# A change to a kernel

A Trainium2 kernel in raw Bass. Each change is traced through the code before it is run; then its result is given, and at the end why.

## The inputs

From the reference program:

~~~python
D_MODEL = 1024
BATCH = 1
SEQ = 256
DEPTH = 2
DEC_BATCH = 8
DEC_SEQ = 4
PAST_LEN = 2048
PAGE_SIZE = 128
N_AB_LAYERS = (DEPTH + 1) // 2
N_C_LAYERS = DEPTH // 2
H_A = 8
N_A = 64
C_A = H_A * N_A
W_LORA = 64
A_LORA = 64
G_LORA = 128
A_SHIFT_COLS = 3 * C_A + W_LORA + A_LORA + G_LORA
RWKV_GN_EPS = 64e-5
H_B = 4
DK_B = 128
DV_B = 128
C_B = H_B * DV_B
RET_CHUNK = 128
ROPE_THETA = 10000.0
RET_GN_EPS = 1e-5
AB_COLS = A_SHIFT_COLS + 2 * H_B * DK_B + 2 * C_B
H_C = 8
DK_C = 128
DV_C = 128
C_C = H_C * DV_C
CONV_W = 4
GDN_CHUNK = 64
N_QKV_C = 2 * H_C * DK_C + C_C
C_COLS = N_QKV_C + 2 * H_C + C_C
D_FF = 2816
LN_EPS = 1e-5
DEEPNORM_ALPHA = (2 * DEPTH) ** 0.25
DEEPNORM_BETA = (8 * DEPTH) ** -0.25
kernel_name = 'rwkv7_retnet_gdn_macaron_deepnorm_step'
~~~

The reference program's inputs, by name, type and shape:

~~~text
x_prompt: float32 [1, 256, 1024]
x_sample: float32 [8, 4, 1024]
state_rwkv_shift: float32 [1, 8, 1792]
state_rwkv: float32 [1, 8, 8, 64, 64]
state_ret: float32 [1, 8, 4, 128, 128]
state_gdn_conv: float32 [1, 8, 3, 3072]
state_gdn: float32 [1, 8, 8, 128, 128]
ln_g: float32 [2, 3, 1024]
ln_b: float32 [2, 3, 1024]
ffn_w_gate: float32 [2, 2, 1024, 2816]
ffn_w_up: float32 [2, 2, 1024, 2816]
ffn_w_down: float32 [2, 2, 2816, 1024]
ab_w_in: float32 [1, 1024, 3840]
ab_w_out: float32 [1, 1024, 1024]
rwkv_mu: float32 [1, 1792]
rwkv_w0: float32 [1, 512]
rwkv_w2: float32 [1, 64, 512]
rwkv_a0: float32 [1, 512]
rwkv_a2: float32 [1, 64, 512]
rwkv_g2: float32 [1, 128, 512]
rwkv_k_k: float32 [1, 512]
rwkv_k_a: float32 [1, 512]
rwkv_r_k: float32 [1, 8, 64]
rwkv_gn_g: float32 [1, 512]
rwkv_gn_b: float32 [1, 512]
ret_gn_g: float32 [1, 512]
ret_gn_b: float32 [1, 512]
gdn_w_in: float32 [1, 1024, 4112]
gdn_conv_w: float32 [1, 4, 3072]
gdn_A_log: float32 [1, 8]
gdn_dt_bias: float32 [1, 8]
gdn_norm_g: float32 [1, 128]
gdn_w_out: float32 [1, 1024, 1024]
~~~

## The kernel

This version passes the check below. Parts that the changes do not touch are left out, as marked.

~~~python
from contextlib import ExitStack
import numpy as np
import concourse.bass as bass
from concourse import mybir
F32 = mybir.dt.float32
F32R = mybir.dt.float32r
ALU = mybir.AluOpType
ACT = mybir.ActivationFunctionType
P = 128
D = 1024
DT = D // P
SEQ, DB, DS = 256, 8, 4
NS = DB * DS
# ... lines 14 to 16 left out
ALPHA = 4.0 ** 0.25
# ... lines 18 to 24 left out
QKV = 24
PADW = 3 + SEQ + DB * 7
# ... lines 27 to 31 left out
RAW, SPL = 4, 2
STAGES = []
for _f, _m in ((0, None), (None, "ab"), (1, None), (2, None), (None, "gdn"), (3, None)):
    if _f is not None:
        STAGES += [(f"up{_f}", "up", 2 * FT), (f"down{_f}", "down", 2 * DT)]
    elif _m == "ab":
        STAGES += [("za", "za", ZA), ("zb", "zb", ZB), ("abo", "abo", DT)]
# ... lines 39 to 45 stand in the diff
def layout_constants():
    s = np.arange(P)[:, None]
    t = np.arange(P)[None, :]
    f = np.float32
    allc, ab, gd = {}, {}, {}
    allc["ident"] = np.eye(P)
    allc["ones"] = np.ones((P, P))
# ... lines 53 to 67 left out
    first = np.zeros(T, bool)
    first[0:SEQ:CH] = True
    first[SEQ::DS] = True
    allc["scan"] = np.tile(np.where(first, 0.0, 1.0)[None], (P, 1))
    allc["selb"] = (s // DS == np.arange(DB)[None, :])
    allc["seqs"] = (s % NS // DS == np.arange(DB)[None, :])
# ... lines 74 to 80 left out
    half = np.linspace(0.0, 1.0, 64, dtype=f)
    inv = (f(1.0) / (f(10000.0) ** half)).astype(f)
    pos = np.concatenate([np.arange(SEQ), np.tile(2048 + np.arange(DS), DB)]).astype(f)
# ... lines 84 to 98 left out
    for group in (allc, ab, gd):
        at, parts = 0, []
        for k, v in group.items():
# ... lines 102 to 104 left out
            parts.append(a)
        arrays.append(np.ascontiguousarray(np.concatenate(parts, 1)))
# ... lines 107 to 120 left out
def plan_jobs():
# ... lines 122 to 143 left out
    jobs.extend(("sS", t) for t in range(4))
# ... lines 145 to 159 left out
    jobs.append(("dvn", 3))
# ... lines 161 to 166 left out
    for ck in range(4):
        if ck > 0:
            jobs.append(("dKS", ck))
        jobs.extend([[], [], [("dsU", 1)], [("dsT", 1)]][ck])
        jobs.extend(("dU", ck, e) for e in range(2))
        jobs.append(("dnrm", ck - 1) if ck else ("dsT", 0))
        jobs.extend(("dKV", ck, e) for e in range(2))
        jobs.extend([[("dsX", 1)], [], [("dsO", 1)], [("dnrm", 4)]][ck])
    jobs.append(("dnrm", 3))
# ... lines 176 to 194 left out
TABLE, UNITS, _ = stage_table()
# ... lines 196 to 211 left out
PHASE_STAGES["ab0"] = ["za", "zb", "abo"]
PHASE_STAGES["gdn0"] = ["ba", "qk", "v", "zg", "gdo"]
NORM_STAGE = {0: "down0", 1: "abo", 2: "down1", 3: "down2", 4: "gdo", 5: "down3"}
# ... lines 215 to 220 left out
A_Z, A_KT, A_BATCH = 0, 0, 1152
A_A, A_CUM, A_EIN, A_EE = 4736, 5888, 7040, 8192
A_LD, A_KK, A_TB, A_GATE = 9344, 10496, 11648, 12800
A_NAT, A_XK, A_GT, A_H, A_S, A_PC, A_LC, A_SH = 13952, 18560, 21632, 22656, 23680, 24704, 24752, 24880
# ... lines 225 to 227 left out
G_C, G_ZG, G_RAW, G_ACC, G_CIN = 0, 6912, 9216, 16776, 17400
G_COUT, G_L2, G_SQ = 18000, 19200, 23808
G_BATCH, G_PAD, G_XV, G_XK, G_KD, G_SMALL = 9216, 15360, 17664, 19712, 21760, 23808
def delta_kernel(nc, a):
    ctx = ExitStack()
    with ctx:
# ... lines 234 to 236 left out
        def sem(name):
            if name not in _sems:
                _sems[name] = ctx.enter_context(nc.semaphore(name))
            return _sems[name]
# ... lines 241 to 296 left out
        def stage_read(eng, stage):
            kind, n, u0, use = TABLE[stage]
            for b in range(4):
                mine = sum(1 for k in range(n) if k % 4 == b and (kind != "down" or k % 2 == 0))
                if mine:
                    eng.wait_ge(bank_free[b], use[b] + mine)
# ... lines 303 to 305 left out
        def low_parts(eng, ops, version, first, src):
            for d in range(first, DT, 2):
                eng.wait_ge(x_hi, DT * version + d + 1)
                ops.tensor_tensor(xlo[:, d, :], src(d), xhi[:, d, :].bitcast(F32), ALU.subtract
                                  ).then_inc(x_lo[first], 1)
        def bc(ap, dim, n):
            v = ap.unsqueeze(dim)
            shape = list(v.shape)
            shape[dim] = n
            return v.to_broadcast(shape)
        def units(eng, n, body, peel=False, loop=True):
            loops = max((n - 2) // 4, 0) if loop else 0
            first = 1 if peel and loops else 0
# ... lines 319 to 331 left out
        a_nat = m(A_NAT, 3, 3, 512)
# ... lines 333 to 345 left out
        s_x, s_u = (m(A_SX + 512 * i, 8, 64, rows=slice(0, NS)) for i in range(2))
        s_vb, s_ub = (m(A_BATCH + 4096 * i, 8, DB, 64, rows=slice(0, NS)) for i in range(2))
        g2w2 = mixc[:, CONST_AB.shape[1]:CONST_AB.shape[1] + 1024]
        NROW = slice(0, NS)
# ... lines 350 to 353 left out
        def mask4(name, w, rows=slice(0, P)):
            return bc(C(name, rows)[:, 0:w], 1, 4)
        def half(c):
            return slice(CH * c, CH * c + CH)
        def chunk(j, c):
            return slice(P * j + CH * c, P * j + CH * c + CH)
        def wide8(name):
            return bc(C(name), 1, 8)
# ... lines 362 to 364 left out
        b_s0 = m(B_S0, 4, DB, P)
        b_vn, b_kz = m(B_VN, 3, 4, P), m(B_KZ, 3, 4, P)
        b_at = m(B_AT, 2, 4, P)
        b_sat = m(B_SAT, 4, NS, rows=NROW)
        b_s = m(B_S, 2, 4, P)
        b_ot, b_qx = m(B_OT, 4, T), m(B_QX, 4, T)
        b_vb = m(B_VB, 4, DB, P, rows=NROW)
        a_rs = m(A_GT, 4, T)
        b_rt = r[:].rearrange("p (d t) -> p d t", d=8)
        def ab_tensor(pe, env):
            start, stage = env["start"], env["stage"]
            def fin(ins, key):
                ins.then_inc(filled[bank_of(key)], 1)
# ... lines 378 to 397 left out
            def keep_busy(n):
                for _ in range(n):
                    pe.matmul(gemm[0][:, 0:SEQ], C("mean"), xsum[:, 0:SEQ], start=True, stop=True)
            stage("za", 1, behind)
            wait_count(pe, bank_free[0], TABLE["zb"][3][0])
# ... lines 403 to 406 left out
            for mt in NAT_ORDER:
                if mt == 0:
                    keep_busy(11)
# ... lines 410 to 412 left out
                elif mt == 1:
                    keep_busy(7)
# ... lines 415 to 425 left out
            for j in range(2):
                for q in range(2):
                    banks = [start(("gram", j, e, q)) for e in range(2)]
                    for tl in range(2):
                        t = 2 * q + tl
                        for x_, src in enumerate((a_kk, a_kt)):
                            for c in range(2):
                                ck, at = chunk(j, c), tl * 256 + x_ * P
                                mms = [pe.matmul(banks[e][half(c), at:at + P], src[half(e), t, ck],
# ... lines 435 to 437 left out
            for j in range(2):
                banks = [start(("MV", j, c)) for c in range(2)]
                if j == 0:
                    keep_busy(5)
                pe.wait_ge(*out(("nat", j, 0)))
                pe.wait_ge(*out(("gram", j, 1, 1)))
                for hd in range(HA):
                    w = slice(hd * CH, hd * CH + CH)
                    mms = [pe.matmul(banks[c][half(c), w], AT[j][half(c), hd, 128:192], a_nat[half(c), j, 0, w],
# ... lines 447 to 450 left out
            for j in range(2):
# ... lines 452 to 454 left out
                for g in range(2):
                    banks = [start(("UW", j, c, g)) for c in range(2)]
                    for hl in range(4):
                        hd = 4 * g + hl
                        mms = [pe.matmul(banks[c][half(c), hl * P:hl * P + P], TT[j][half(c), hd, :],
# ... lines 460 to 466 left out
                banks = [start(("OH", j, c)) for c in range(2)]
                for hd in range(HA):
                    t, po = halves(hd)
                    w, o = slice(hd * CH, hd * CH + CH), slice(t * CH, t * CH + CH)
                    for first in (True, False):
                        for c in range(2):
                            lhs = a_nat[half(c), j, 0, w] if first else a_xk[half(c), j, hd, 0:64]
                            pe.matmul(banks[c][po, o], lhs, AT[j][half(c), hd, 192:256] if first else
                                      AT[j][half(c), hd, 64:128], start=first, stop=not first)
                for hd in range(HA):
                    t, po = halves(hd)
                    w, o = slice(hd * CH, hd * CH + CH), slice(256 + t * CH, 256 + t * CH + CH)
                    for first in (True, False):
                        mms = [pe.matmul(banks[c][po, o], a_nat[half(c), j, 1 if first else 2, w],
                                         a_nat[half(c), j, 0, w] if first else a_xk[half(c), j, hd, 0:64],
                                         start=first, stop=not first) for c in range(2)]
                for c in range(2):
                    fin(mms[c], ("OH", j, c))
                banks = [start(("QG", j, c)) for c in range(2)]
                for hd in range(HA):
                    t, po = halves(hd)
                    w = slice(hd * CH, hd * CH + CH)
                    for at, rhs in ((0, [AT[j][half(c), hd, 64:128] for c in range(2)]),
                                    (256, [a_nat[half(c), j, 2, w] for c in range(2)])):
                        mms = [pe.matmul(banks[c][po, at + t * CH:at + t * CH + CH], a_xk[half(c), j, hd, 64:128],
# ... lines 492 to 496 left out
            for c in range(1, 4):
                banks = [start(("chain", c, e)) for e in range(2)]
# ... lines 499 to 504 left out
                for t in range(4):
                    mms = [pe.matmul(banks[e][half(e), t * 64:(t + 1) * 64], a_gt[half(e), t, c, :],
# ... lines 507 to 509 left out
                keep_busy(2)
            for e in range(2):
                pe.wait_ge(*out(("chain", 3, e)))
            for q in range(2):
                banks = [start(("OS", q, e)) for e in range(2)]
                for t in (2 * q, 2 * q + 1):
                    for c in range(1, 4):
                        o = (t % 2) * SEQ + c * 64
                        mms = [pe.matmul(banks[e][half(e), o:o + 64], state(c, t, half(e)),
# ... lines 519 to 523 left out
            banks = [start(("sgram", e)) for e in range(2)]
            for t in range(4):
                for at, src in ((0, a_kk), (64, a_kt)):
                    mms = [pe.matmul(banks[e][NROW, t * P + at:t * P + at + 64], src[half(e), t, J2],
# ... lines 528 to 530 left out
            keep_busy(3)
# ... lines 532 to 534 left out
            for h in range(HA):
                mm = pe.matmul(bank[NROW, h * 64:(h + 1) * 64], s_at[:, h, 64:96],
                               a_nat[NROW, 2, 0, h * 64:(h + 1) * 64], start=True, stop=True)
# ... lines 538 to 541 left out
            for h in range(HA):
                mm = pe.matmul(bank[NROW, h * NS:(h + 1) * NS], s_a[:, h, :], s_t[:, h, :], start=True, stop=True)
            fin(mm, ("sY", 0))
            banks = [start(("sP", e)) for e in range(2)]
            pe.wait_ge(sem("rwkv_in"), 16)
            for t in range(4):
                for b in range(DB):
                    o, at = (t * DB + b) * 8, SEQ + DS * b
                    mms = [pe.matmul(banks[e][half(e), o:o + 8], a_s0[half(e), t, b, :],
# ... lines 551 to 555 left out
            for h in range(HA):
                mm = pe.matmul(bank[NROW, h * NS:(h + 1) * NS], s_y[:, h, :], s_tt[:, h, :], start=True, stop=True)
# ... lines 558 to 561 left out
            for t in range(4):
                mm = pe.transpose(bank[NROW, t * P:(t + 1) * P], s_xt[:, t, :], C("ident"))
# ... lines 564 to 567 left out
            for h in range(HA):
                mm = pe.matmul(bank[NROW, h * 64:(h + 1) * 64], s_tt[:, h, :], s_x[:, h, :], start=True, stop=True)
            fin(mm, ("sU", 0))
            bank = start(("sO", 0))
            pe.wait_ge(*out(("sU", 0)))
            for t in range(4):
                for first in (True, False):
                    for e in range(2):
                        h = 2 * t + e
                        lhs, at = (a_nat[NROW, 2, 0, h * 64:(h + 1) * 64], 96) if first else (s_u[:, h, :], 32)
# ... lines 578 to 593 stand in the diff
                for t in range(4):
                    bank = start((key, t))
                    fin(pe.matmul(bank[:, 0:T], C("blk"), src[:, t, :], start=True, stop=True), (key, t))
            def by_token(key, t0, j):
                bank = start((key, j))
                for h in range(4):
                    mm = pe.transpose(bank[0:P if j < 2 else NS, h * P:(h + 1) * P], b_z[:, t0 + h, tok(j)], C("ident"))
                fin(mm, (key, j))
            def scores(j):
                rows, cols = (slice(0, P), P) if j < 2 else (NROW, NS)
# ... lines 604 to 609 left out
            def from_state(h):
                bank = start(("rQ", h))
                for b in range(DB):
# ... lines 613 to 615 left out
            zb_use = TABLE["zb"][3]
# ... lines 617 to 649 left out
            stage("zb", 1, behind_zb)
# ... lines 651 to 663 left out
            def ret_out(h):
# ... lines 665 to 668 left out
                fin(pe.matmul(bank[:, SEQ:T], b_vn[NROW, 2, h, :], b_sat[:, h, :], start=True, stop=True), ("rO", h))
# ... lines 670 to 689 left out
            def behind_abo(k):
# ... lines 691 to 693 left out
                if k < 4:
                    for q in range(2):
                        bank = start(("rsS", k, q))
                        fin(pe.matmul(bank[:, 0:512], b_kz[NROW, 2, k, :], b_vb[:, k, 4 * q:4 * q + 4, :],
                                      start=True, stop=True), ("rsS", k, q))
            stage("abo", 2, behind_abo)
        def invert_tensor(pe, start, fin, tag, tm, tt, ym, am):
            for l in range(1, LEVELS):
                last = l == LEVELS - 1
                for j in range(2):
                    banks = [start(("Y", tag, j, c, l)) for c in range(2)]
# ... lines 705 to 710 left out
                    for h in range(8):
                        mms = [pe.matmul(banks[c][half(c), h * CH:h * CH + CH], am[j][half(c), h, :],
# ... lines 713 to 716 left out
                for j in range(2):
                    banks = [start((name, tag, j, c, l)) for c in range(2)]
# ... lines 719 to 723 left out
                    for h in range(8):
                        mms = [pe.matmul(banks[c][half(c), h * CH:h * CH + CH], lhs[j][half(c), h, :],
# ... lines 726 to 728 left out
        def ab_scalar(act, env):
# ... lines 730 to 734 left out
            def rows_in(i, j, u0, use):
# ... lines 736 to 768 left out
            env["stage"]("za", rows_in)
# ... lines 770 to 773 left out
            for mt in NAT_ORDER[:3]:
                for j in range(3):
# ... lines 776 to 780 left out
                    else:
                        copy(key, a_nat[0:w, j, mt, :], jb(key)[0:w])
# ... lines 783 to 800 left out
            for key, dst, n, sc in ((("sMV", 0), s_x, 512, 1.0), (("sY", 0), s_y, 256, 1.0)):
                act.wait_ge(*full(key))
                copy(key, dst, jb(key, n)[NROW].rearrange("p (h t) -> p h t", h=8), sc)
            for e in range(2):
                key = ("sP", e)
                act.wait_ge(*full(key))
                src = jb(key, 256)[half(e)].rearrange("p (t b x s) -> p t b x s", t=4, b=DB, x=2)
                nc.scalar.activation(s_xt[half(e), :, :].rearrange("p t (b s) -> p t b s", b=DB), src[:, :, :, 0, :],
                                     ACT.Copy)
                copy(key, a_ld[half(e), :, SEQ:T].rearrange("p t (b s) -> p t b s", b=DB), src[:, :, :, 1, :])
            key = ("sU", 0)
            act.wait_ge(*full(key))
            copy(key, s_u, jb(key)[NROW].rearrange("p (h t) -> p h t", h=8), -1.0)
            act.wait_ge(*out(("gnm", 3)))
            nc.scalar.activation(m(A_KK, 1152), m(A_LD, 1152), ACT.Square).then_inc(sem("gn_sq"), 1)
            def between_zb(i, j, u0, use):
# ... lines 817 to 839 left out
            env["stage"]("zb", between_zb)
# ... lines 841 to 869 left out
            env["stage"]("abo", env["idle"])
# ... lines 871 to 878 left out
        def ab_vector(dve, env):
# ... lines 880 to 885 left out
            def shift(i, j, u0, use):
                k = 4 * i + j
                t = ZA_ORDER[k]
                dve.wait_ge(bank_free[j], use[j] + i + 1)
# ... lines 890 to 919 left out
                elif k == 10:
# ... lines 921 to 925 left out
                    V.tensor_tensor(es, cs[:, :, :, DS - 1:DS].to_broadcast([P, 4, DB, DS]), cs,
# ... lines 927 to 934 left out
            env["stage"]("za", shift)
# ... lines 936 to 950 left out
            for j in range(3):
# ... lines 952 to 954 left out
                read(V.tensor_copy(a_nat[0:w, j, 2, :], jb(key)[0:w]), key)
            dve.wait_ge(sem("operands"), 1)
            for j in range(2):
                for q in range(2):
                    for e in range(2):
                        key = ("gram", j, e, q)
                        dve.wait_ge(*full(key))
                        read(V.tensor_tensor(AT[j][:, 4 * q + e:4 * q + e + 3:2, :],
                                             jb(key).rearrange("p (h c) -> p h c", h=2), bc(C("upc"), 1, 2),
# ... lines 964 to 1006 left out
            for e in range(2):
# ... lines 1008 to 1010 left out
                src = jb(key)[NROW].rearrange("p (h x c) -> p h x c", h=4, x=2)
                for xx in range(2):
                    ins = V.tensor_tensor(o[:, :, xx, :], src[:, :, xx, :], mask4("up4", 64, NROW), ALU.mult)
# ... lines 1014 to 1016 left out
            link(V.tensor_tensor(s_tt, lt, bc(C("lev0", NROW)[:, 0:NS], 1, 8), ALU.mult))
            link(V.tensor_tensor(s_tt, bc(C("ident", NROW)[:, 0:NS], 1, 8), s_tt, ALU.subtract))
            V.transpose(m(A_SAT + 1024, 256, rows=NROW), m(A_SAT + 1280, 256, rows=NROW)).then_inc(sem("s_t0"), 1)
            key = ("sXT", 0)
            dve.wait_ge(*full(key))
            read(V.tensor_tensor(s_tt, s_tt, jb(key, 256)[NROW].rearrange("p (h t) -> p h t", h=8),
                                 ALU.subtract), key)
            dve.wait_ge(*out(("sMV", 0)))
            key = ("sX", 0)
            dve.wait_ge(*full(key))
            read(V.tensor_tensor(s_x, s_x, jb(key)[NROW].rearrange("p (h v) -> p h v", h=8), ALU.add), key)
            dve.wait_ge(*out(("sU", 0)))
            selb = C("selb", NROW)
            V.tensor_tensor(s_ub, bc(s_u, 2, DB), bc(bc(selb, 1, 8), 3, 64), ALU.mult).then_inc(sem("s_vb"), 1)
            for e in range(2):
                dve.wait_ge(*out(("sP", e)))
            key = ("sO", 0)
            dve.wait_ge(*full(key))
            read(V.tensor_tensor(a_ld[:, :, SEQ:T], jb(key, P).rearrange("p (t c) -> p t c", t=4), a_ld[:, :, SEQ:T],
                                 ALU.add), key)
            for t in range(4):
                key = ("sS", t)
                dve.wait_ge(*full(key))
                dve.wait_ge(sem("s0_faded"), t + 1)
# ... lines 1041 to 1050 left out
            def between_zb(i, j, u0, use):
# ... lines 1052 to 1081 left out
                elif k in (12, 13):
                    for q in ((0,) if k == 12 else (1, 2)):
# ... lines 1084 to 1086 left out
                        read(V.scalar_tensor_tensor(out=b_kz[w, q, :, :], in0=jb(key)[w].rearrange(
                            "p (h k) -> p h k", h=4), scalar=QSCALE, in1=bc(C("zeta" if q < 2 else "zeta4", w), 2, P),
# ... lines 1089 to 1091 left out
            def decayed(j):
                if j < 2:
                    key, dst, src, dec = ("ratt", j), b_at[:, j, :, :], jb(("ratt", j)), C("rdec")
                else:
                    key = ("rsatt", 0)
                    dst, src, dec = b_sat, jb(key, P)[NROW], C("rdec4", NROW)
# ... lines 1098 to 1102 left out
            env["stage"]("zb", between_zb)
# ... lines 1104 to 1136 left out
            low_parts(dve, V, 2, 0, lambda d: a_gate[:, d, :] if d < 4 else b_ot[:, d - 4, :])
            to_residual = env["residual"](ALPHA, "out")
            def between_abo(i, j, u0, use):
                k = 4 * i + j
                to_residual(i, j, u0, use)
# ... lines 1142 to 1150 left out
            env["stage"]("abo", between_abo)
# ... lines 1152 to 1167 left out
        def ab_pool(pool, env):
            link = env["link"]
            G = nc.gpsimd
            pool.dma_start(a_sh, a["shift_in"]).then_inc(sem("shift_in"), 16)
            G.memset(a_zp[:, :, 0:1], 0.0)
            pool.wait_ge(sem("shift_in"), 16)
            G.tensor_copy(a_zp[:, :, 1 + SEQ:ZPW].rearrange("p t (b s) -> p t b s", s=5)[:, :, :, 0], a_sh
                          ).then_inc(sem("shift_pad"), 1)
            at = PCOLS["ka"][0]
            link(G.tensor_scalar(a_km, par[:, at:at + 4], 1.0, None, ALU.subtract))
            pool.wait_ge(*out(("lora_a", 3)))
            for t in range(4):
                ins = G.tensor_scalar(a_k1[:, t, :], a_a[:, t, :], pc("ka", t), a_km[:, t:t + 1], ALU.mult,
# ... lines 1181 to 1183 left out
            G.tensor_tensor(a_z[:, 4:8, :], a_k1, a_z[:, 4:8, :], ALU.mult).then_inc(sem("k_scaled"), 1)
            pool.wait_ge(sem("k_scaled"), 1)
            pool.wait_ge(sem("shifted"), 10)
            link(G.tensor_tensor(a_rk, a_z[:, 0:4, :], a_z[:, 4:8, :], ALU.mult))
            for t in range(4):
                ins = G.tensor_scalar(a_rk[:, t, :], a_rk[:, t, :], pc("rk", t), None, ALU.mult)
            ins.then_inc(sem("rk"), 1)
            pool.wait_ge(sem("ein"), 1)
            G.tensor_tensor(kr[:, :, 1, :], a_z[:, 0:4, :], a_ein, ALU.mult).then_inc(sem("rp"), 1)
            stage_read(pool, "za")
            G.tensor_copy(a_lc, a_zp[:, :, SEQ:ZPW:5]).then_inc(sem("last_rows"), 1)
# ... lines 1195 to 1198 left out
            G.tensor_tensor(m(A_A, 1152), m(A_A, 1152), m(A_EE, 1152), ALU.mult).then_inc(sem("operands_pool"), 1)
            pool.wait_ge(sem("operands"), 1)
            G.tensor_tensor(a_gt, bc(bc(C("id64"), 1, 4), 1, 4), bc(a_pc[:, :, 0:4], 3, 64), ALU.mult
# ... lines 1202 to 1208 left out
            vn = a_nat[NROW, 2, 0, :].rearrange("p (h v) -> p h v", h=8)
            pool.wait_ge(*out(("nat", 2, 0)))
            G.tensor_tensor(s_vb, bc(vn, 2, DB), bc(bc(C("selb", NROW), 1, 8), 3, 64),
                            ALU.mult).then_inc(sem("s_vb"), 1)
# ... lines 1213 to 1215 left out
            G.tensor_tensor(s_a, lt, bc(C("lev1", NROW)[:, 0:NS], 1, 8), ALU.mult).then_inc(sem("s_masked"), 1)
# ... lines 1217 to 1221 left out
            for t in range(4):
                G.tensor_tensor(a_s0[:, t, :, :], a_s0[:, t, :, :], bc(a_pc[:, t, 4:12], 2, 64), ALU.mult
                                ).then_inc(sem("s0_faded"), 1)
            for t in range(4):
                pool.wait_ge(*out(("sS", t)))
# ... lines 1227 to 1229 left out
            for t in range(8):
                pool.wait_ge(*full(("rot", t)))
                G.tensor_tensor(b_z[:, t, :], b_z[:, t, :], C("cos"), ALU.mult).then_inc(sem("cosine"), 1)
            pool.wait_ge(sem("gn_done"), 4)
            G.tensor_tensor(m(A_GATE, 1152), m(A_LD, 1152), m(A_GATE, 1152), ALU.mult).then_inc(sem("y_rwkv"), 1)
            pool.wait_ge(sem("stored"), 48)
            pool.wait_ge(*out(("rvn", 2)))
            for h in range(4):
                ins = G.tensor_tensor(b_vb[:, h, :, :], bc(b_vn[NROW, 2, h, :], 1, DB), bc(C("selb", NROW), 2, P),
# ... lines 1239 to 1242 left out
            low_parts(pool, G, 2, 1, lambda d: a_gate[:, d, :] if d < 4 else b_ot[:, d - 4, :])
# ... lines 1244 to 1257 left out
        g_c = m(G_C, QKV, T)
# ... lines 1259 to 1302 left out
        def gdn_tensor(pe, env):
            start, stage = env["start"], env["stage"]
            def fin(ins, key):
                ins.then_inc(filled[bank_of(key)], 1)
# ... lines 1307 to 1403 left out
            def updates(y):
                banks = [start(("dsS", 1, y, h)) for h in range(4)]
# ... lines 1406 to 1423 left out
            for l in range(1, LEVELS):
                for j in range(2):
                    banks = [start(("Y", "d", j, e, l)) for e in range(2)]
# ... lines 1427 to 1449 left out
                for j in range(2):
                    banks = [start(("X", "d", j, e, l)) for e in range(2)]
# ... lines 1452 to 1476 left out
            for b in range(4):
                wait_count(pe, bank_free[b], TABLE["gdo"][3][b])
            for _ in range(6):
                pe.matmul(gemm[3][:, 0:SEQ], C("mean"), xsum[:, 0:SEQ], start=True, stop=True)
            for ck in range(4):
# ... lines 1482 to 1505 left out
                banks = [start(("dU", ck, e)) for e in range(2)]
# ... lines 1507 to 1550 left out
        def gdn_scalar(act, env):
# ... lines 1552 to 1587 left out
            def squares(k):
                for t in (2 * k, 2 * k + 1):
# ... lines 1590 to 1592 left out
                    nc.scalar.activation(g_sq[:, t % 4, :], g_c[:, t, :], ACT.Square).then_inc(sem("qk_sq"), 1)
# ... lines 1594 to 1642 left out
            env["stage"]("v", conv_in(16, squares))
# ... lines 1644 to 1649 left out
            env["stage"]("zg", gate)
# ... lines 1651 to 1679 left out
            for ck in range(4):
# ... lines 1681 to 1694 left out
                else:
                    if ck == 3:
                        to_channels(1)
                        act.wait_ge(*out(("dsT", 1)))
                        nc.scalar.activation(g_c[:, 0:HC, J2], g_out[:, :, J2], ACT.Square).then_inc(sem("o_sq"), 1)
                    logs(ck - 1)
                for e in range(2):
                    act.wait_ge(sem(f"o_full{e}"), ck + 1)
                    src = gemm[e][:, 0:SEQ].rearrange("p (h t) -> p h t", h=4)
                    ins = nc.scalar.activation(g_c[:, e:HC:2, ch_of(ck)], src, ACT.Square)
# ... lines 1705 to 1714 left out
            act.wait_ge(sem("gdn_s_stored0"), 64)
            for d in range(DT):
                act.wait_ge(sem("y_gdn"), d // 4 + 1)
                nc.scalar.activation(xhi[:, d, :], g_c[:, 16 + d, :], ACT.Copy).then_inc(x_hi, 1)
            env["stage"]("gdo", env["idle"])
# ... lines 1720 to 1722 left out
        def gdn_vector(dve, env):
# ... lines 1724 to 1729 left out
            def none(i, j, u0, use):
                pass
            def conv(k0, behind):
                def consume(i, j, u0, use):
                    k = i * 4 + (k0 + j)
                    dve.wait_ge(bank_free[j], i + (use[j] + 1))
# ... lines 1736 to 1759 left out
            env["stage"]("ba", none)
# ... lines 1761 to 1774 left out
            for n, src in enumerate((rows_b, rows_g, rows_e)):
                rows = slice(0, HC) if n == 0 else R32
                own = C("sel8", rows).rearrange("p (h c) -> p h c", h=HC)[:, :, 0:NS]
                V.tensor_tensor(q_rows[n], bc(src[:, J2], 1, HC), own, ALU.mult).then_inc(sem("rows4"), 1)
            env["stage"]("qk", conv(0, None))
# ... lines 1780 to 1786 left out
            env["stage"]("v", conv(16, l2_max))
# ... lines 1788 to 1805 left out
            def between(i, j, u0, use):
                k = 4 * i + j
                if k == 0:
# ... lines 1809 to 1811 left out
                    for e in range(2):
                        V.tensor_tensor(g_dif[half(e)], g_gb[half(e), e::2, 0:SEQ].rearrange(
                            "p h (c t) -> p h c t", c=4), bc(g_tok[half(e), 1], 3, CH), ALU.subtract
# ... lines 1815 to 1836 left out
            env["stage"]("zg", between)
            def sample_system():
# ... lines 1839 to 1848 left out
                V.tensor_tensor(q_am, q_a, bc(C("low1"), 1, 2), ALU.mult)
                link(V.tensor_tensor(q_tt, q_a, bc(C("low0"), 1, 2), ALU.mult))
                link(V.tensor_tensor(q_tt, bc(C("ident"), 1, 2), q_tt, ALU.subtract))
# ... lines 1852 to 1859 left out
            def sample_out(g):
                key = ("dsO", g)
                dve.wait_ge(*full(key))
                read(V.tensor_tensor(q_o[:, g, :], q_o[:, g, :], jb(key, P), ALU.add), key)
            def by_sequence(g):
                if g:
                    for i in range(2):
# ... lines 1867 to 1874 stand in the diff
                    o = g_s0[4 + h][:, 4 * y:4 * y + 4, :]
                    read(V.tensor_tensor(o, o, jb(key).rearrange("p (b v) -> p b v", b=4), ALU.add), key)
            def round_in(n):
                y, pair = n // 2, n % 2
                for i in range(2):
                    h = 2 * pair + i
                    dve.wait_ge(sem(f"round_full{i}"), n + 1)
# ... lines 1882 to 1885 left out
            for l in range(1, LEVELS):
                if l in (2, 3):
                    if l == 3:
                        dve.wait_ge(sem("g_aq"), 1)
                    for ck in (2 * l - 4, 2 * l - 3):
                        key = ("dkn", ck)
                        dve.wait_ge(*full(key))
                        read(V.tensor_tensor(g_kd[:, ck], jb(key).rearrange("p (h c) -> p h c", h=4),
                                             bc(g_tok[:, 2, :, ck], 2, P), ALU.mult), key)
# ... lines 1895 to 1902 left out
                for j in range(2):
# ... lines 1904 to 1908 left out
                    else:
                        V.tensor_tensor(g_tm4[:, 2 * j:2 * j + 2], g_tm4[:, 2 * j:2 * j + 2],
                                        bc(g_tok[:, 0, 2 * j:2 * j + 2, :], 3, CH), ALU.mult).then_inc(sem("g_tb"), 1)
# ... lines 1912 to 1954 left out
            into_states(0)
            dve.wait_ge(sem("s_gated"), 1)
            dve.wait_ge(sem("rms"), 1)
            dve.wait_ge(sem("o_gated"), 4)
            V.tensor_tensor(g_out[:, :, J2], g_out[:, :, J2], q_rms, ALU.mult).then_inc(sem("o_normed"), 1)
            for q in range(2):
                o = g_out[:, hs(q), 0:SEQ].rearrange("p h (c t) -> p h c t", c=4)
                V.tensor_tensor(o, o, m(G_XV, 4, HC, CH).rearrange("p c h t -> p h c t")[:, hs(q)], ALU.mult
# ... lines 1963 to 1970 stand in the diff
            stage_read(pool, "down2")
            pool.dma_start(g_cin, a["conv_in"]).then_inc(sem("conv_in"), 16)
            G.memset(g_raw[:, :, 0:3], 0.0)
            pool.wait_ge(sem("conv_in"), 16)
            G.tensor_copy(g_raw[:, :, 3 + SEQ:PADW].rearrange("p k (b s) -> p k b s", s=7)[:, :, :, 0:3],
                          g_cin).then_inc(sem("conv_pad"), 1)
            pool.wait_ge(sem("conv_rows"), 1)
# ... lines 1978 to 1981 left out
            def pads(g, k_):
                for x_, src in enumerate((k_, g_c[:, hs(g), J2])):
                    ins = G.tensor_copy(q_pad[:, x_].rearrange("p h (b i) -> p h b i", i=36)[:, :, :, 0:DS],
# ... lines 1985 to 1987 left out
            link(G.memset(q_pad, 0.0))
            for j in range(2):
                pool.wait_ge(sem("g_dexp"), j + 1)
                G.tensor_tensor(g_lt4[:, 2 * j:2 * j + 2], m(G_BATCH + 3072, 4, 4, CH)[:, 2 * j:2 * j + 2],
                                bc(g_tok[:, 0, 2 * j:2 * j + 2, :], 3, CH), ALU.mult).then_inc(sem("g_weighed"), 1)
                G.tensor_tensor(g_aq[j], g_ym[j], bc(C("upc")[:, CH:2 * CH], 1, 8), ALU.mult
                                ).then_inc(sem("g_weighed"), 1)
            pool.wait_ge(sem("g_dexp"), 3)
            G.tensor_tensor(q_aq, q_e, bc(C("up4b"), 1, 2), ALU.mult).then_inc(sem("q_up"), 1)
            def sample_inputs():
                pool.wait_ge(sem("qk_norm"), 2)
                stage_read(pool, "zg")
                G.tensor_copy(q_vs, g_c[:, 16:24, J2])
                G.tensor_copy(q_ks, g_c[:, 8:16, J2]).then_inc(sem("q_stacked"), 1)
# ... lines 2002 to 2005 left out
                G.tensor_copy(g_egc[:, :, 0:4], g_gb[:, :, CH - 1:SEQ:CH])
                link(G.tensor_copy(g_egc[:, :, 4:12], g_gb[:, :, SEQ + DS - 1:T:DS]))
                for h in (6, 7):
                    pool.dma_start(g_s0[h], a["gdn_in"][:, h]).then_inc(sem("gdn_in1"), 16)
            def gate(n):
# ... lines 2011 to 2014 left out
                G.tensor_tensor(o, o, g_zg[:, :, ch_of(n)], ALU.mult).then_inc(sem("o_gated"), 1)
            for l in range(1, LEVELS):
                for j in range(2):
# ... lines 2018 to 2022 left out
                    G.tensor_tensor(g_am[j], g_lt[j], wide8(f"lowc{l}"), ALU.mult).then_inc(sem("g_masked"), 1)
                if l == 1:
                    sample_inputs()
                else:
# ... lines 2027 to 2030 left out
                    o = g_c[:, 4 * q:4 * q + 4, 0:SEQ]
                    G.tensor_tensor(o, o, g_gb[:, hs(q % 2), 0:SEQ], ALU.mult).then_inc(sem("q_scaled"), 1)
            pool.wait_ge(*full(("dsX", 0)))
            pads(1, q_ks[:, 4:8, :])
            for h in range(4):
                G.tensor_tensor(g_s0[h], g_s0[h], bc(g_egc[:, h, 4:12], 2, P), ALU.mult).then_inc(sem("s0_scaled"), 1)
# ... lines 2037 to 2040 left out
            def scale_states(heads):
                pool.wait_ge(*full(("dsX", 1)))
                for h in heads:
                    G.tensor_tensor(g_s0[h], g_s0[h], bc(g_egc[:, h, 4:12], 2, P), ALU.mult
                                    ).then_inc(sem("s0_scaled"), 1)
            for ck in range(1, 4):
                for e in range(2):
                    pool.wait_ge(*out(("dKV", ck - 1, e)))
                    G.tensor_tensor(g_s[ck % 2][:, e], g_s[(ck + 1) % 2][:, e], bc(g_egc[:, e::2, ck], 2, P), ALU.mult
                                    ).then_inc(sem("faded"), 1)
                if ck == 3:
                    for h in range(4):
                        pool.wait_ge(sem(f"round_free{h % 2}"), 3 + h // 2)
                        pool.dma_start(a["gdn_s"][:, h], g_s0[h]).then_inc(sem("gdn_s_stored0"), 16)
                gate(ck - 1)
                if ck < 3:
                    scale_states((2 + 2 * ck, 3 + 2 * ck))
            gate(3)
            for e in range(2):
                pool.wait_ge(*out(("dKV", 3, e)))
                pool.dma_start(a["gdn_p"][:, e::2, :], g_s[1][:, e]).then_inc(sem("gdn_p_stored"), 16)
            for h in range(4):
                for y in range(2):
                    pool.wait_ge(*out(("dsS", 1, y, h)))
                pool.dma_start(a["gdn_s"][:, 4 + h], g_s0[4 + h]).then_inc(sem("gdn_s_stored1"), 16)
            pool.wait_ge(sem("gdn_s_stored0"), 64)
            low_parts(pool, G, 6, 1, lambda d: g_c[:, 16 + d, :])
            pool.wait_ge(sem("gdn_s_stored1"), 64)
        block = ctx.enter_context(nc.Block())
        phases = PHASES
        @block.sync
        def _(sp):
            for st in [s for ph in phases for s in PHASE_STAGES[ph]]:
                kind, n, u0, _ = TABLE[st]
                src, row, w = (a["w2"], W2_ROW[st], UW2) if kind == "down" else (a["w1"], W1_ROW[st], UW1)
                def load(i, j, u0=u0, src=src, row=row, w=w):
                    sp.wait_ge(lo_ready, i * 4 + (u0 + j - RAW + 1))
# ... lines 2078 to 2118 left out
        def _(pe):
            at = [0]
            def start(key):
                assert JOBS[key] == at[0], (key, at[0])
                at[0] += 1
                wait_count(pe, *empty(key))
                return jobb[bank_of(key)]
            def stage(name, version, behind=None, late=None):
                kind, n, u0, use = TABLE[name]
# ... lines 2128 to 2131 left out
                def body(i, j):
# ... lines 2133 to 2146 left out
                    if kind != "down" or j % 2 == 0:
                        wait_count(pe, bank_free[j], i + use[j])
                    for q in range(parts):
                        w = slice(q * P, (q + 1) * P)
                        first = q == 0 and f0 == 0
# ... lines 2152 to 2154 left out
                        pe.matmul(bank[:, 0:w_], whi[s][:, w], hi[:, f0 + q, 0:w_], start=first, stop=False)
# ... lines 2156 to 2167 left out
                units(pe, n, body, peel=True, loop=kind not in WRITTEN_OUT)
# ... lines 2169 to 2193 left out
            env = dict(start=start, stage=stage)
            for ph in phases:
                kind, n = ph[:-1], int(ph[-1])
                if kind == "ffn":
                    stage(f"up{n}", FFN_VERSION[n], late={v: k for k, v in LATE_SCALE.items()}.get(n))
                    stage(f"down{n}", n)
# ... lines 2200 to 2206 left out
        def _(act):
# ... lines 2208 to 2212 left out
            def stage(name, consume):
                kind, n, u0, use = TABLE[name]
                def body(i, j):
                    w = next_width(u0, kind, i, j)
                    if kind not in SPLIT_FIRST:
                        consume(i, j, u0, use)
                    if w and not left_to_norm(name, i, j):
                        split_hi(act, i, u0 + j + 2, w)
                    if kind in SPLIT_FIRST:
                        consume(i, j, u0, use)
                units(act, n, body, peel=u0 == 0 or kind in SPLIT_FIRST, loop=kind not in WRITTEN_OUT)
            def silu(i, j, u0, use):
                if j % 2 == 0:
                    act.wait_ge(unit_done, i * 4 + (u0 + j + 1))
                    if j == 0 or j == 2:
                        wait_count(act, bank_free[j + 1], i + use[j + 1])
                    nc.scalar.activation(sg[:, j // 2, 0:T], gemm[j][:, 0:T], ACT.Silu).then_inc(bank_free[j], 1)
            def late_stage(name, k):
                kind, n, u0, use = TABLE[name]
                def body(i, j):
                    if not isinstance(i, int) or i or j:
                        split_hi(act, i, u0 + j + 2, next_width(u0, kind, i, j))
                    if j % 2 == 0:
                        act.wait_ge(bank_free[j], i + (use[j] + 1))
# ... lines 2237 to 2239 left out
            def idle(i, j, u0, use):
# ... lines 2241 to 2243 left out
            def norm(n):
# ... lines 2245 to 2248 left out
                if late:
                    split_hi(act, 0, second_unit(n), width(second_unit(n)))
                    nc.scalar.activation(xhi_all[:, :, T:TX], bc(par[:, LN_B + DT * n:LN_B + DT * n + DT], 2, 2), ACT.Copy
# ... lines 2252 to 2291 left out
            env = dict(link=link, stage=stage, idle=idle)
# ... lines 2293 to 2308 left out
        def _(dve):
# ... lines 2310 to 2314 left out
            def stage(name, consume):
                kind, n, u0, use = TABLE[name]
# ... lines 2317 to 2325 left out
            def gated(ffn):
                def consume(i, j, u0, use):
                    if j % 2 == 1:
                        h = j // 2
                        dve.wait_ge(unit_done, i * 4 + (u0 + j + 1))
                        dve.wait_ge(bank_free[j - 1], i + (use[j - 1] + 1))
# ... lines 2332 to 2335 left out
            def late_stage(name, k):
                kind, n, u0, use = TABLE[name]
                V = nc.vector
                def body(i, j):
# ... lines 2340 to 2348 left out
                    if j % 2 == 1:
                        dve.wait_ge(bank_free[j], i + (use[j] + 1))
# ... lines 2351 to 2355 left out
            def residual(scale, kind, late=None):
                def consume(i, j, u0, use):
                    if kind == "down":
                        if j % 2 == 0:
                            return
                        bank, d = j - 1, i * 2 + j // 2
                        if late is not None:
                            dve.wait_ge(sem("x_late"), d + (DT * late + 1))
                    else:
                        bank, d = j, i * 4 + j
                    dve.wait_ge(unit_done, i * 4 + (u0 + j + 1))
                    nc.vector.scalar_tensor_tensor(out=r3[:, d, :], in0=x[:, d, :], scalar=scale,
                                                   in1=gemm[bank][:, 0:T], op0=ALU.mult,
                                                   op1=ALU.add).then_inc(bank_free[bank], 1)
                return consume
# ... lines 2371 to 2442 left out
        def _(pool):
# ... lines 2444 to 2450 left out
            def sum_tiles(n):
                kind, _, _, use = TABLE[NORM_STAGE[n]]
                for d in range(DT - 1):
                    bank = 2 * (d % 2) if kind == "down" else d % 4
                    pool.wait_ge(bank_free[bank], use[bank] + (d // 2 if kind == "down" else d // 4) + 1)
# ... lines 2456 to 2461 left out
            def split_hidden(ffn):
                use = TABLE[f"up{ffn}"][3]
                def tile(i, h):
                    f = i * 2 + h
                    if ffn == 0:
                        pool.wait_ge(bank_free[2 * h + 1], i + (use[2 * h + 1] + 1))
# ... lines 2468 to 2600 left out
~~~

## The check

Each version is built for the chip and then run in the instruction-level simulator with its race detector on. The run must end, and the outputs must be finite and agree with the reference within bounds. A version can fail by a data race, a semaphore race, a deadlock, NaN or inf, wrong values, a read of memory that it has not written, or a refusal by the build. The simulator fills memory that was never written with NaN and refuses most reads of bytes that still belong to an earlier tile.

## Change 1, to the kernel above

~~~diff
--- before.py
+++ after.py
@@ -39,7 +39,7 @@
     else:
         STAGES += [("ba", "ba", 1), ("qk", "conv", 16), ("v", "conv", 8), ("zg", "gate", 8), ("gdo", "out", DT)]
 SPLIT_FIRST = ("conv", "gate", "za", "zb")
-WRITTEN_OUT = ("za", "zb", "abo")
+WRITTEN_OUT = ("za", "zb", "abo", "out")
 WARM = 16
 ZA_ORDER = [12, 13, 4, 5, 6, 7, 0, 1, 2, 3, 8, 9, 10, 11]
 ZPW = 1 + SEQ + DB * 5
@@ -578,16 +578,18 @@
                         mm = pe.matmul(bank[half(e), t * NS:(t + 1) * NS], lhs, s_at[:, h, at:at + NS],
                                        start=first, stop=not first)
             fin(mm, ("sO", 0))
-            keep_busy(5)
-            pe.wait_ge(sem("s_vb"), 2)
-            for t in range(4):
-                bank = start(("sS", t))
-                for first in (True, False):
+            banks = []
+            for first in (True, False):
+                pe.wait_ge(sem("s_vb"), 1 if first else 2)
+                for t in range(4):
+                    if first:
+                        banks.append(start(("sS", t)))
                     for e in range(2):
                         h = 2 * t + e
-                        mm = pe.matmul(bank[half(e), 0:512], a_nat[NROW, 2, 1 if first else 2, h * 64:(h + 1) * 64],
+                        mm = pe.matmul(banks[t][half(e), 0:512], a_nat[NROW, 2, 1 if first else 2, h * 64:(h + 1) * 64],
                                        (s_vb if first else s_ub)[:, h, :, :], start=first, stop=not first)
-                fin(mm, ("sS", t))
+                    if not first:
+                        fin(mm, ("sS", t))
             for k in (("OS", 1, 0), ("OS", 1, 1), ("sO", 0)):
                 pe.wait_ge(*out(k))
             def head_sums(key, src):
@@ -1867,8 +1869,8 @@
                         dve.wait_ge(sem(f"round_full{i}"), 4)
                 dve.wait_ge(*out(("dsU", g)))
                 V.tensor_tensor(q_um, bc(q_u[:, g, :], 1, DB), bc(C("seqs"), 2, P), ALU.mult).then_inc(sem("q_um"), 1)
-            def into_states(y):
-                for h in range(4):
+            def into_states(y, heads=range(4)):
+                for h in heads:
                     key = ("dsS", 1, y, h)
                     dve.wait_ge(*full(key))
                     dve.wait_ge(sem("s0_scaled"), 4 + h + 1)
@@ -1963,8 +1965,13 @@
                                 ).then_inc(sem("y_gdn"), 1)
             dve.wait_ge(sem("gdn_s_stored0"), 64)
             low_parts(dve, V, 6, 0, lambda d: g_c[:, 16 + d, :])
-            into_states(1)
-            env["stage"]("gdo", env["residual"](ALPHA, "out"))
+            residual = env["residual"](ALPHA, "out")
+            def with_states(i, j, u0, use):
+                residual(i, j, u0, use)
+                k = 4 * i + j
+                if 1 <= k <= 4:
+                    into_states(1, (k - 1,))
+            env["stage"]("gdo", with_states)
         def gdn_pool(pool, env):
             link = env["link"]
             G = nc.gpsimd
~~~

### Trace

1. The diff, hunk by hunk.
 a. `WRITTEN_OUT` gains `"out"`, the kind of stage `gdo` (8 units, gemm banks 0 to 3). It alters how `units` emits that stage.
 b. `ab_tensor`: `keep_busy(5)` goes. The sS work becomes a pass over t = 0..3 with `s_vb` after wait 1, then a pass with `s_ub` after wait 2. Four job banks are open at once.
 c. `into_states(y, heads=range(4))` gains a head list.
 d. The DVE tail of gdn: `into_states(1)` leaves its place before stage `gdo`. It is spread over units k = 1..4, each time after the residual of that unit.

2. Hunk a. For n = 8, `loops = max((8 - 2) // 4, 0)` is 1 with looping on and 0 with it off, so `first` is 0 and all units have integer indices. Unit and bank numbers in `residual` stay the same: `bank, d = j, i * 4 + j`, wait `i * 4 + (u0 + j + 1)`. Trips k = 0, 4, 7 give banks 0, 0, 3 and tiles 0, 4, 7. `1 <= k <= 4` needs an integer k, which the unrolled form gives if the DVE stage passes the same flag. That line is left out, and so is the body of `units`. Nothing printed speaks against it.

3. Hunk b, semaphore. Both the pool multiply into `s_vb` and the DVE multiply into `s_ub` add 1 to `s_vb`. Could the DVE's increment meet `wait_ge(..., 1)` while the pool's data is missing? The DVE issues its multiply after `dve.wait_ge(*out(("sU", 0)))`. That depends on sY, whose matmul reads `s_a`. The pool writes `s_a` after `s_vb` in program order, with `.then_inc(sem("s_masked"), 1)`. The PE's wait on `s_masked` lies in left-out lines, but sY reads `s_a` and needs it. For the Pool queue, the Trainium skill's GPSIMD page says each core starts N+1 only after its share of N, and an instruction completes when all eight cores are done. Completion of `s_a` therefore covers `s_vb`. The value is already 1 from the pool before either the PE or the DVE gets here, so only the pool's increment meets the first wait.

4. Hunk b, operands. The first pass reads `a_nat[NROW, 2, 1, ...]`, which the scalar engine copies in the NAT loop before its sU copy. The PE has waited `out(("sU", 0))` before sO. The second pass reads index 2, which the DVE copies before `s_ub`, and wait 2 covers both. The operands are in SBUF and the outputs in PSUM, legal for matmul.

5. Hunk b, banks. Do four open banks wrap onto each other, or wait for something that never comes? `updates` opens `banks = [start(("dsS", 1, y, h)) for h in range(4)]`, so four consecutive jobs have four banks. If job banks rotate over four, sS3 takes sO's bank. The DVE reads sO after `full(("sO", 0))`, sP and sU, none of which need sS, and sO's `fin` is issued before. `start` keeps the order 0, 1, 2, 3, so the JOBS assertion holds.
 Each (t, e) writes its 64 partitions and 512 columns with start=True, then accumulates with start=False. No other start falls in that bank and quadrant between the two. `fin` comes after the last matmul of each bank. The sums are sound.

6. Removal of `keep_busy(5)`. It only wrote scratch into gemm bank 0 and carried no wait or increment. The hunk closes.

7. Hunk c. The default is unchanged. `(k - 1,)` over k = 1..4 gives heads 0, 1, 2, 3, each once. The `s0_scaled` waits are 5, 6, 7, 8, as before.

8. Hunk d. Who waits for the reads that moved? `into_states(1, (h,))` does `read(...)` on key `("dsS", 1, 1, h)`, which is what `out(("dsS", 1, 1, h))` counts. The pool has:
 `for h in range(4): for y in range(2): pool.wait_ge(*out(("dsS", 1, y, h)))`, then a store, then
 `pool.wait_ge(sem("gdn_s_stored0"), 64)` and
 `low_parts(pool, G, 6, 1, lambda d: g_c[:, 16 + d, :])`.
 So the pool writes the odd tiles xlo 1, 3, 5, 7 of version 6 only after the DVE has read all four y = 1 jobs.

9. What needs those tiles? The DVE writes only tiles 0, 2, 4, 6 (`low_parts(dve, V, 6, 0, ...)`). Version 6 of x is the input of stage `gdo`. Each `out` unit makes one output tile of 128 from all 8 contraction tiles, by high and low parts; the visible high-part matmul has `stop=False`, and the low-part lines are left out. Unit 0 is complete only after its products with xlo 1, 3, 5, 7, hence after `x_lo[1]` has its four increments from the pool. The exact wait line is left out, but without it the PE would read tiles not yet written.

10. The chain by hand on the new DVE code.
 k = 0: `residual` waits `unit_done` at `u0 + 1`. No head is done, as `1 <= 0` is false.
 k = 1: `residual` waits `u0 + 2`, and only then comes `into_states(1, (0,))`.
 For `u0 + 1` the PE must finish unit 0, which needs xlo 1, 3, 5, 7. The pool has not issued them, since it stands at `out(("dsS", 1, 1, 0))`. That count rises only by the DVE's read for head 0, which stands behind k = 0 and k = 1.
 The cycle is DVE, PE, pool, DVE.

11. Is there a way out of the cycle? Could another read raise the same bank count? y = 0 was read by `into_states(0)`, one count per job; the y = 1 job of that bank has its reader only in `into_states(1)`. A later job in that bank would be read later still. Could the pool run `low_parts` earlier? It is one in-order queue, and a wait blocks what follows. Before the change, `into_states(1)` stood before the stage and needed only `full` and `s0_scaled`, so the pool was released before any unit had to finish. The new order removes that release.

12. The other gdn engines only join the wait. The scalar engine fills xhi from `y_gdn` and `gdn_s_stored0`, both reached. The ab phase, with hunk b, runs earlier and closed cleanly in steps 3 to 6. The forecast is a hang on every schedule at the start of `gdo`: the DVE waits for unit 0, the PE for the pool's low parts, and the pool for the DVE's state reads. What remains open is only the left-out PE lines that consume xlo.

Verdict before the run: it deadlocks (chance of passing: 4 in 100).

### Result

The version deadlocked.

~~~text
DeadlockException: Deadlock detected!
simulate(): machine quiescent with 44 timeline(s) still parked — deadlock:
  core 0 I-10164: parked on SemWait { wait: SyncWait { sync_type: semaphore, id: 106, ant_name: Some("unit_done"), wait_mode: sem_ge_imm, wait_value: Some(252), wait_reg: None }, receive_overhead_ns: 8 }
  core 0 I-12410: parked on SemWait { wait: SyncWait { sync_type: semaphore, id: 106, ant_name: Some("unit_done"), wait_mode: sem_ge_imm, wait_value: Some(252), wait_reg: None }, receive_overhead_ns: 7 }
  core 0 I-13217: parked on SemWait { wait: SyncWait { sync_type: semaphore, id: 118, ant_name: Some("drained3"), wait_mode: sem_ge_imm, wait_value: Some(76), wait_reg: None }, receive_overhead_ns: 8 }
  core 0 I-642: parked on SemWait { wait: SyncWait { sync_type: semaphore, id: 105, ant_name: Some("lo_ready"), wait_mode: sem_ge_imm, wait_value: Some(254), wait_reg: None }, receive_overhead_ns: 0 }
  core 0 I-7595: parked on SemWait { wait: SyncWait { sync_type: semaphore, id: 121, ant_name: Some("x_lo_odd"), wait_mode: sem_ge_imm, wait_value: Some(25), wait_reg: None }, receive_overhead_ns: 29 }
[cut]
~~~

## Trying a fix

Steps 8 to 11 found it: `x_lo_odd` 25 is the PE wanting version 6's first odd tile (6 * 4 + 1), `drained3` 76 likely the pool's head wait, and `unit_done` 252 includes unit 0's residual. Moving the pool's low parts before its state stores supplies the release.

~~~diff
--- before.py
+++ after.py
@@ -2067,10 +2067,10 @@
                 pool.wait_ge(*out(("dKV", 3, e)))
                 pool.dma_start(a["gdn_p"][:, e::2, :], g_s[1][:, e]).then_inc(sem("gdn_p_stored"), 16)
+            pool.wait_ge(sem("gdn_s_stored0"), 64)
+            low_parts(pool, G, 6, 1, lambda d: g_c[:, 16 + d, :])
             for h in range(4):
                 for y in range(2):
                     pool.wait_ge(*out(("dsS", 1, y, h)))
                 pool.dma_start(a["gdn_s"][:, 4 + h], g_s0[4 + h]).then_inc(sem("gdn_s_stored1"), 16)
-            pool.wait_ge(sem("gdn_s_stored0"), 64)
-            low_parts(pool, G, 6, 1, lambda d: g_c[:, 16 + d, :])
             pool.wait_ge(sem("gdn_s_stored1"), 64)
         block = ctx.enter_context(nc.Block())
~~~

The low parts need only `gdn_s_stored0` and `x_hi`, neither of which stands behind the moved state reads, so unit 0 can finish and the DVE can reach every head. The stores keep their waits. The risk is a left-out overlay of `xlo` or `r3` with `g_s0[4:8]`, or one ordered only through the `dsS` waits. The old order let low parts run beside those stores, which speaks against it. Chance of passing: 84 in 100.

The patched version passed the check.

The pass confirms that the pool's place for its odd low parts closed the cycle, and that nothing hidden behind it fails the check; the patched version was not run on a chip. It cures the fault and keeps all four hunks. It gives up issuing the stores of heads 4 to 7 ahead of the odd low parts. Having the DVE write the odd tiles too, before stage `gdo`, is another place to mend, untested.

## Why change 1 failed

Each queue issues in program order, so a wait also holds back whatever later work on that queue another engine needs; the rule comes from the code. Before the change, `into_states(1)` stood ahead of stage `gdo` and released the pool. A chip has the same waits, so it would hang too (not run); the Trainium skill's hang-debugging page lists unsatisfiable semaphore waits as a cause of hangs.

The trace in hindsight. The forecast was right, by the right cause: steps 8 to 10 decided it, and step 11 names the protection in the passing kernel.

Steps 2, 5 and 9 leaned on left-out lines: the DVE's loop flag, the rotation of job banks, and the PE's wait on the low parts. The message settles step 9. The patched version keeps hunks a and b and passes, which bears out the results of steps 2 and 5.

Step 3 closed the shared `s_vb` by a chain through `s_masked`, whose PE wait is left out. The patched version still shares that semaphore and passed with the race detector on. That agrees with the step: the DVE's increment is ordered after the pool's, which the first wait counts, so it is safe there.

To carry over. When work that another queue waits for moves behind new waits on its own queue, find every queue that waits for that work, and check whether anything later on those queues is needed, directly or through other engines, before the new waits can be met.
